# A change to a kernel

A Trainium2 kernel in raw Bass. Each change is traced through the code before it is run; then its result is given, and at the end why.

## The inputs

From the reference program:

~~~python
D_MODEL = 1024
BATCH = 1
SEQ = 1024
DEPTH = 1
GRID_W = 64
CTX_LEN = 256
H_A = 8
KV_A = 2
G_A = H_A // KV_A
DH_A = 64
WINDOW = 128
BLOCK = 128
BAND = BLOCK + 2 * WINDOW
H_B = 8
NOPE_B = 64
ROPE_B = 32
V_B = 64
Q_RANK = 384
KV_RANK = 256
MLA_SCALE = (NOPE_B + ROPE_B) ** -0.5
W_QA = H_A * DH_A
W_KA = KV_A * DH_A
W_VA = KV_A * DH_A
IN_WIDTHS = (W_QA, W_KA, W_VA, Q_RANK, KV_RANK, ROPE_B)
IN_DIM = sum(IN_WIDTHS)
SPLIT_POINTS = tuple(int(v) for v in np.cumsum(IN_WIDTHS)[:-1])
MIX_DIM = H_A * DH_A + H_B * V_B
N_EXPERTS = 16
CAP_FACTOR = 2
D_FF = 512
ROPE_BASE = 10000.0
EPS = 1e-6
CHUNK = 64
GDN_HEADS = 4
GDN_DK = 128
GDN_DV = 128
GDN_CONV = 4
ATT_HEADS = 8
ATT_DH = 64
ATT_BAND = 9
REL_CLIP = 128
D_FF_2 = 2816
FFN_CONV = 3
KEY_A = GDN_HEADS * GDN_DK
VAL_A = GDN_HEADS * GDN_DV
WIDTH_B = ATT_HEADS * ATT_DH
IN_SIZES = (KEY_A, KEY_A, VAL_A, VAL_A, GDN_HEADS, GDN_HEADS,
            WIDTH_B, WIDTH_B, WIDTH_B, D_MODEL, D_MODEL)
D_IN = sum(IN_SIZES)
def setup_inputs(seed=0):
    out = dict(first_inputs(seed))
    for name, value in second_inputs(seed + 1).items():
        if name != "x":
            out[name + "_2"] = value
    return out
def setup_inputs(seed=0):
    import zlib
    import numpy as np
    out = dict(_drawn_inputs(seed))
    spreads = {}
    factors = {'ctx': 2.696,
     'b_mod': 6.66,
     'norm_attn': 8.0,
     'norm_ffn': 6.896,
     'sink': 8.0,
     'q_norm': 8.0,
     'kv_norm': 8.0,
     'w_q_up': 2.856,
     'norm_mix_w_2': 4.714,
     'gdn_norm_w_2': 7.558,
     'norm_ffn_w_2': 13.36,
     'conv_ffn_b_2': 14.256,
     'norm_final_w_2': 7.48,
     'rel_bias_2': 3.419}
    for name, (base, spread) in spreads.items():
        noise = np.random.default_rng([zlib.crc32(name.encode()), seed]).standard_normal(out[name].shape)
        drawn = base * np.exp(spread * noise) if base else spread * noise
        out[name] = __import__('jax').numpy.asarray(drawn.astype(out[name].dtype))
    for name, factor in factors.items():
        out[name] = (out[name] * factor).astype(out[name].dtype)
    return out
~~~

## The kernel

This version passes the check below. Parts that the changes do not touch are left out, as marked.

~~~python
import numpy as np
import concourse.bass as bass
from concourse import mybir
F32 = mybir.dt.float32
BF16 = mybir.dt.bfloat16
U32 = mybir.dt.uint32
I32 = mybir.dt.int32
ALU = mybir.AluOpType
ACT = mybir.ActivationFunctionType
AX = mybir.AxisListType
P = 128
D = 1024
KD = D // P
SEQ, CTX = 1024, 256
NT, NC = SEQ // P, CTX // P
NK = NT + NC
BANK = 512
# ... lines 18 to 26 left out
NE, CAP, FF = 16, 128, 512
KF = FF // P
GH, GDK = 4, 128
# ... lines 30 to 36 left out
        self.eng, self.sem, self.n = eng, sem, 0
# ... lines 38 to 48 left out
        self.ps = nc.alloc_psum_tensor("banks", [P, 8 * BANK], F32)
# ... lines 50 to 52 left out
    def sem(self, name):
        self.mine.append(self.nc.alloc_semaphore(name))
        return self.mine[-1]
# ... lines 56 to 61 left out
    def area(self, name, at, *shape, dtype=F32, parts=P):
        n = int(np.prod(shape)) * (2 if dtype == BF16 else 4) // 4
        assert at + n <= self.words, (name, at, n, self.words)
        return self.nc.alloc_sbuf_tensor_at(name, [parts, *shape], dtype, offset=self.base + 4 * at)
    def bank(self, b, n=BANK):
        return self.ps[:, BANK * b:BANK * b + n]
# ... lines 68 to 104 left out
        last = nc.tensor.matmul(out[32 * (q % 4):32 * (q % 4) + 32, :], silu[:, q, :], w[:, q, :], start=q < 4, stop=q >= 4, skip_group_check=True)
# ... lines 106 to 109 left out
    cleared, silu, sums, copied, columns, link, scales = (c.sem(f"mod_{s}") for s in ("cleared", "silu", "sums", "copied", "columns", "link", "scales"))
    squared, rooted, inverted, normed, turned, by_act, by_dve = (
        c.sem(f"rows_{s}") for s in ("squared", "rooted", "inverted", "normed", "turned", "by_act", "by_dve"))
# ... lines 113 to 206 left out
    squared, rooted, inverted, normed, turned, by_act, by_dve = (
        c.sem(f"late_rows_{s}") for s in ("squared", "rooted", "inverted", "normed", "turned", "by_act", "by_dve"))
# ... lines 209 to 219 left out
    def factors(i):
        t0, n, q = groups[i]
        return (k.scale_a if t0 < NT else k.scale_ac)[:, q:q + 1], k.mod[:, q, t0 // NT:t0 // NT + 1]
# ... lines 223 to 413 left out
def project_latent(c, k, kr4, q_rope):
    nc = c.nc
    made, rotated, spread, act_out, dve_out, link = (c.sem(f"up_{s}") for s in ("made", "rotated", "spread", "out_act", "out_dve", "link"))
    PAIRS, SCALE = HB // 2, QKB ** -0.5
# ... lines 418 to 421 left out
    first = NT // 2
    def bank(n):
        return c.bank(n % 8)
# ... lines 425 to 525 left out
    scored, apart, negmax, exped, sunk, inverted, evened, turned, out_act, out_dve, mixed, taken, link = (
        c.sem(f"{name}_{s}") for s in ("scored", "apart", "negmax", "exped", "sunk", "inverted", "evened", "turned", "out_act", "out_dve",
                                       "mixed", "taken", "link"))
# ... lines 529 to 545 left out
        at = begin(u) + e * pitch(u) + a
# ... lines 547 to 551 left out
    def product(v):
        return c.bank(MIX)[:, 2 * P:3 * P]
    def turn_bank(g, m):
        at = BANK * (TURN + pieces[g][5])
# ... lines 556 to 707 left out
def attend_latent(c, k, name, heads, bufs, d):
    nc = c.nc
    late_made, late_out, apart, begun, scored, negmax, exped, evened, turned, out_act, out_dve, mixed, taken, link = (
        c.sem(f"{name}_{s}") for s in ("late_made", "late_out", "apart", "begun", "scored", "negmax", "exped", "evened", "turned", "out_act", "out_dve", "mixed", "taken", "link"))
# ... lines 712 to 719 left out
    def product():
        return c.bank(7, P)
    def place(p, i):
        return probT[:, p % 2, BANK * i:BANK * i + BANK]
    with nc.Block(no_gpsimd_drain=True) as block:
# ... lines 725 to 739 left out
        def _(pe):
            def score(p):
# ... lines 742 to 745 left out
                for a in range(0, W, CUT):
                    for e in range(2):
                        half = slice(64 * e, 64 * e + 64)
                        first = a in ((0, 256, 768), (0, 512))[e]
# ... lines 750 to 793 left out
            def mix(p):
                pe.wait_ge(out_act, 3 * p + ON_ACT[4])
                pe.wait_ge(out_dve, 2 * p + ON_DVE[3])
                for j in range(NK):
                    for e in range(2):
                        last = nc.tensor.matmul(product()[64 * e:64 * e + 64, :], heads[p].values[e][j],
                                                probT[:, p % 2, P * (NK * e + j):P * (NK * e + j) + P], start=j == 0, stop=j == NK - 1,
                                                skip_group_check=True)
# ... lines 802 to 883 left out
    F = k.F
    x_all, later_x = c.area("x_all", F, 4, D), c.area("x_later", F + 36096, 6, D)
    k.hT = c.area("hT", F + 10240, KD, SEQ)
# ... lines 887 to 967 left out
def mix_and_route(c, k, d):
    nc = c.nc
    product, first_out, combined, w_summed, rows_summed, squared, rooted, inverted, normed, turned, h_by_act, h_by_dve, logits = (
        c.sem(f"mix_{s}") for s in ("product", "first_out", "combined", "w_summed", "rows_summed", "squared", "rooted", "inverted", "normed",
# ... lines 972 to 974 left out
    xn_out, y_out, router_in = [c.sem(f"xn_out{i}") for i in range(4)], c.sem("x1_out"), c.sem("router_in")
    x1, xn, h2T, junk, stat = k.x1, k.xn, k.h2T, k.junk, k.stat
    aff, affT, vals, idxs, idxf, rev, cols, sel = k.route
    wg, wu, wd = k.expert_w
    chosen, rated, rows_out = c.sem("route_chosen"), c.sem("route_rated"), c.sem("route_rows_out")
    slab_in = [c.sem(f"gate_f_slab_in{i}") for i in range(2)]
    slab_summed, slab_out, gate_made, gate_out = (c.sem(f"gate_f_{s}") for s in ("summed", "copied", "made", "out"))
    NR = CAP // 8
    NPAIR, ORDER, COMBINED = NT // 2, (1, 5, 2, 6, 3, 7, 4), 10
    BANK_OF = {1: 0, 2: 0, 6: 1, 5: 2, 3: 3, 7: 1, 4: 3}
    B11, B12, B21, B22 = (k.w_out[half][:, 4 * low:4 * low + 4, :] for low in range(2) for half in range(2))
    T1, T2, T4 = k.mix_T12[:, 0], k.mix_T12[:, 1], k.mix_T4[:, :, :]
    def rows_of(t, low):
        return k.OT[:, 4 * low:4 * low + 4, P * t:P * t + P]
    def row_sums(p, i):
        return k.mix_S[:, p % 2, i]
    def factors(p, m):
        a, b = 2 * p, 2 * p + 1
        return {1: (rows_of(a, 0), B11), 2: (rows_of(a, 1), B21), 3: (row_sums(p, 2), B22), 4: (rows_of(b, 1), T4),
                5: (row_sums(p, 0), T1), 6: (row_sums(p, 1), T2), 7: (rows_of(b, 0), B12)}[m]
    def made(p, m):
        return 7 * p + ORDER.index(m) + 1
    def added(p, n):
        return COMBINED * p + n
# ... lines 999 to 1002 left out
    with nc.Block(no_gpsimd_drain=True) as block:
        @block.sync
        def _(sp):
# ... lines 1006 to 1009 left out
            def rows_out_of(t):
                sp.wait_ge(normed, t + 1)
                sp.dma_start(k.xn_dram[P * t:P * t + P, :], xn[:, t % 4, :]).then_inc(xn_out[t % 4], 16)
                sp.dma_start(k.y_dram[P * t:P * t + P, :], x1[:, t, :]).then_inc(y_out, 16)
            for t in range(NT - 2):
                rows_out_of(t)
            sp.wait_ge(product, 7 * NPAIR)
            for i in range(2):
                sp.dma_start(k.gate_slab[i][:, :, :], d["w_mod"][10 + i]).then_inc(slab_in[i], 16)
            sp.wait_ge(combined, COMBINED * NPAIR)
            sp.dma_start(wg[0][:, :, :], d["w_gate"][0]).then_inc(k.wg_in[0], 16)
# ... lines 1021 to 1033 stand in the diff
        def _(pool):
            pool.wait_ge(k.w_out_gated, KD)
            for p in range(NPAIR):
# ... lines 1037 to 1039 left out
                nc.gpsimd.tensor_tensor(row_sums(p, 0), rows_of(b, 0), rows_of(b, 1), ALU.add).then_inc(rows_summed, 1)
                pool.wait_ge(rows_summed, n + 1)
                nc.gpsimd.tensor_tensor(row_sums(p, 1), row_sums(p, 0), rows_of(a, 0), ALU.subtract).then_inc(rows_summed, 1)
                nc.gpsimd.tensor_tensor(rows_of(b, 0), rows_of(a, 0), rows_of(b, 0), ALU.subtract).then_inc(rows_summed, 1)
# ... lines 1044 to 1049 stand in the diff
            pool.wait_ge(chosen, 1)
            nc.gpsimd.indirect_dma_start(out=xn[:, 0, :], out_offset=None, in_=k.xn_dram,
                                         in_offset=bass.IndirectOffsetOnAxis(ap=k.idxT[:, 0:1], axis=0)).then_inc(k.gathered[0], 16)
        @block.tensor
        def _(pe):
            def mix(p, m):
                if m == 2:
                    pe.wait_ge(first_out, p + 1)
                elif m in (7, 4):
                    pe.wait_ge(combined, added(p, {7: 2, 4: 5}[m]))
                elif p:
# ... lines 1061 to 1063 left out
                if m in (5, 6, 7, 4):
                    pe.wait_ge(w_summed, {5: 1, 6: 2, 7: 3, 4: 4}[m])
                x, w = factors(p, m)
                for q in range(4):
                    last = nc.tensor.matmul(c.bank(BANK_OF[m]), x[:, q, :], w[:, q, :], start=q == 0 and m != 2, stop=q == 3,
                                            skip_group_check=True)
# ... lines 1070 to 1089 left out
            def pick(t):
                pe.wait_ge(rows_out, t + 1)
                nc.tensor.matmul(c.bank(6 + t // 4)[:, NE * (t % 4):NE * (t % 4) + NE], k.rated[:, t % 2, :], k.pick16[:, :], start=True, stop=True,
                                 skip_group_check=True).then_inc(logits, 1)
# ... lines 1094 to 1191 left out
        def _(dve):
            step = Chain(dve, link)
            def add(out, x, y, op, after):
                dve.wait_ge(combined, after)
                nc.vector.tensor_tensor(out, x, y, op).then_inc(combined, 1)
# ... lines 1197 to 1231 left out
            nc.vector.tensor_tensor(T2, B22, T1, ALU.subtract).then_inc(w_summed, 1)
            nc.vector.tensor_tensor(B12, B22, B12, ALU.subtract).then_inc(w_summed, 1)
            dve.wait_ge(w_summed, 2)
            nc.vector.tensor_tensor(T4, T2, B21, ALU.subtract).then_inc(w_summed, 1)
            low, high = slice(0, BANK), slice(BANK, D)
            for p in range(NPAIR):
# ... lines 1238 to 1245 left out
                dve.wait_ge(first_out, p + 1)
# ... lines 1247 to 1290 left out
            step(nc.vector.tensor_tensor(sel[:, 5, :], sel[:, 5, :], sel[:, 4, :], ALU.mult))
            step(nc.vector.scalar_tensor_tensor(k.idxT[:, :], sel[:, 5, :], 512.0, sel[:, 3, :], ALU.add, ALU.add))
            dve.sem_inc(chosen, 1)
# ... lines 1294 to 1321 stand in the diff
            sp.wait_ge(s["y_added"], 16 * (NE - 1))
            for t in range(PLACED):
                sp.dma_start(k.x2[:, t, :], k.y_dram[P * t:P * t + P, :]).then_inc(k.tile_in[t], 16)
        @block.gpsimd
        def _(pool):
# ... lines 1327 to 1332 left out
            for e in range(NE):
                if e + 4 < NE:
                    pool.wait_ge(s["x_turned"], e + 1)
# ... lines 1336 to 1338 left out
                pool.wait_ge(s["y_made"], 2 * (e + 1))
                if e:
                    pool.wait_ge(s["y_added"], 16 * e)
                nc.gpsimd.indirect_dma_start(out=k.y_dram, out_offset=bass.IndirectOffsetOnAxis(ap=k.idxT[:, e:e + 1], axis=0),
                                             in_=y[e % 2][:, :], in_offset=None, compute_op=ALU.add).then_inc(s["y_added"], 16)
        @block.tensor
        def _(pe):
# ... lines 1346 to 1384 stand in the diff
                    down(e - 1)
                turn_h(e)
            down(NE - 1)
        @block.scalar
        def _(act):
# ... lines 1390 to 1422 stand in the diff
                    dve.wait_ge(s["y_added"], 16 * (e - 1))
                for half in range(2):
# ... lines 1425 to 1440 stand in the diff
            nc.vector.tensor_scalar(k.places[:, :], k.places[:, :], k.last_slot[:, 0:1], None, ALU.is_equal)
            result(NE - 1)
def join_blocks(c, k, d, loads, x, xw, junk, stat, hT, w_z, w_ba, ring, ring_in, ba_rows, z, w_v, T, T3):
    nc = c.nc
    squared, weighed, weighed_sq, rooted, inverted, scaled, passed, rooted2, inverted2, normed, turned, by_act, by_dve = (
        c.sem(f"join_{s}") for s in ("squared", "weighed", "weighed_squared", "rooted", "inverted", "scaled", "passed", "rooted2", "inverted2",
                                     "normed", "turned", "by_act", "by_dve"))
    warmed, placed, joined = c.sem("join_warmed"), c.sem("join_placed"), c.sem("join_joined")
    last_y = k.moe[-1][(NE - 1) % 2]
    x_out, mix_in = [c.sem(f"x2_out{i}") for i in range(NT)], c.sem("norm_mix_in")
    rows_summed, ba_made, ba_out, ba_picked = c.sem("z_rows_summed"), c.sem("ba_made"), c.sem("ba_out"), c.sem("ba_picked")
    product, copied, gated, stored = (c.sem(f"z_{s}") for s in ("product", "copied", "weighed", "stored"))
    k.z_stored = stored
    B11, B12, B21, B22 = (hT[:, 4 * a:4 * a + 4, BANK * b:BANK * b + BANK] for a in range(2) for b in range(2))
    with nc.Block(no_gpsimd_drain=True) as block:
        @block.sync
        def _(sp):
            sp.dma_start(k.norm_mix[:, :], d["norm_mix"]).then_inc(mix_in, 16)
            for dst, src in loads:
                sp.dma_start(dst, src).then_inc(k.second_in, 16)
# ... lines 1461 to 1463 left out
            sp.wait_ge(k.y_added, 16 * NE)
            for t in range(PLACED, NT):
                sp.dma_start(x[:, t, :], k.y_dram[P * t:P * t + P, :]).then_inc(k.tile_in[t], 16)
            for t in range(NT):
                sp.wait_ge(scaled, t + 1)
                sp.dma_start(k.x_dram[P * t:P * t + P, :], x[:, t, :]).then_inc(x_out[t], 16)
            sp.wait_ge(turned, NT)
            sp.dma_start(w_v[:, :, :], d["w_vb"]).then_inc(k.w_v_in, 16)
            for t in range(NT):
                sp.wait_ge(gated, t + 1)
                sp.dma_start(k.z_dram[t], z[:, t]).then_inc(stored, 16)
            for t in range(NT):
                sp.wait_ge(x_out[t], 16)
# ... lines 1477 to 1483 left out
        def _(pool):
            for t in range(PLACED):
                pool.wait_ge(k.tile_in[t], 16 * 3)
            nc.gpsimd.indirect_dma_start(out=k.y_dram, out_offset=bass.IndirectOffsetOnAxis(ap=k.idxT[:, NE - 1:NE], axis=0),
                                         in_=last_y[:, :], in_offset=None, compute_op=ALU.add).then_inc(k.y_added, 16)
            pool.wait_ge(k.y_added, 16 * NE)
# ... lines 1490 to 1536 left out
        def _(dve):
            def add(t):
                dve.wait_ge(k.tile_in[t], 16 * 3)
                for half in range(2):
                    dve.wait_ge(placed, 2 * t + half + 1)
                    at = slice(BANK * half, BANK * half + BANK)
                    nc.vector.tensor_tensor(x[:, t, at], x[:, t, at], placed_at(t, half), ALU.add).then_inc(joined, 1)
            def first(t):
# ... lines 1545 to 1604 left out
        def _(pe):
# ... lines 1606 to 1615 left out
            def gate(t):
# ... lines 1617 to 1637 left out
            for t in range(NT):
# ... lines 1639 to 1641 left out
                if t == 5:
# ... lines 1643 to 1645 left out
                    for half in range(2):
                        for q in range(KD):
                            g = 32 * (q % 4)
                            last = nc.tensor.matmul(c.bank(6 + half)[g:g + 32, :], w_ba[:, q, :], hT[:, q, BANK * half:BANK * half + BANK],
                                                    start=q < 4, stop=q >= 4, skip_group_check=True)
                    last.then_inc(ba_made, 1)
                if t == 6:
                    pe.wait_ge(ba_out, 1)
                    for i in range(NT):
                        last = nc.tensor.matmul(c.bank(0)[:, 8 * i:8 * i + 8], ba_rows[:, i // 4, P * (i % 4):P * (i % 4) + P], k.pick8[:, :], start=True,
                                                stop=True, skip_group_check=True)
                    last.then_inc(ba_picked, 1)
def first_experts(c, k, d):
    nc, F = c.nc, k.F
    k.x1 = c.area("x1", F + 9216, NT, D)
    k.xn = c.area("xn", F + 17408, 4, D)
    k.h2T = c.area("h2T", F + 21504, 2, KD, P)
    at = F + 23552
# ... lines 1664 to 1668 left out
    k.junk = c.area("route_junk", k.rope_at, D)
    k.gate_slab, k.gate_part = [c.area(f"gate_slab{i}", F + a, KD, BANK) for i, a in enumerate((1024, 5120))], [c.area("gate_part0", k.silu_rows_at + 392, BANK),
                                                                                                         c.area("gate_part1", k.rope_at + D, BANK)]
    k.mix_T12, k.mix_T4 = c.area("w_out_sums", F + 5120, 2, 4, BANK), c.area("w_out_sums4", F + 25600, 4, BANK)
    k.mix_S, k.mix_part = c.area("OT_sums", F + 34560, 2, 3, 4, P), c.area("mix_part", F + 27648, 2, BANK)
    k.valT = c.area("valT", F + 37888, NE)
    k.idxT = c.area("idxT", F + 37904, NE, dtype=U32)
# ... lines 1676 to 1691 stand in the diff
    k.w_z, k.w_z_in = c.area("w_z", F + 5680, KD, 512), c.kept_sem("w_z_in")
    experts(c, k, d)
def layout_experts(x, a):
# ... lines 1695 to 1697 left out
    for n in ("w_gate", "w_up", "w_down"):
# ... lines 1699 to 1701 left out
class Filler:
    def __init__(self, c, k, hT, ring, stage, qkT, d, last_kept):
        self.c, self.k, self.hT, self.ring, self.stage, self.qkT, self.d = c, k, hT, ring, stage, qkT, d
        self.kept = last_kept
        self.product, self.copied = c.sem("side_product"), c.sem("side_copied")
# ... lines 1707 to 1710 left out
        at = max(self.points.values(), default=0)
# ... lines 1712 to 1714 left out
    def multiply(self, pe, key):
        nc = self.c.nc
        while self.n < self.points[key]:
            f, half, q = self.n // 16, self.n // 8 % 2, self.n % 8
            u = self.n // 8
            if q == 0:
                if half == 0:
                    pe.wait_ge(self.w_in[f % 2], 16 * (f // 2 + 1))
                if u >= 2:
                    pe.wait_ge(self.copied, u - 1)
            last = nc.tensor.matmul(self.c.bank(6 + half), self.ring[:, f % 2, q, :], self.hT[:, q, BANK * half:BANK * half + BANK],
                                    start=q == 0, stop=q == 7)
            if q == 7:
                last.then_inc(self.product, 1)
            self.n += 1
    def copy_out(self, act, key):
        nc = self.c.nc
        while 8 * (self.out + 1) <= self.points[key]:
            u = self.out
            f, half = u // 2, u % 2
            if f >= self.kept:
                to = self.qkT[:, f, BANK * half:BANK * half + BANK]
            else:
                to = self.stage[f % 2][:, BANK * half:BANK * half + BANK]
# ... lines 1739 to 1741 left out
            nc.scalar.activation(to, self.c.bank(6 + half), ACT.Identity, scale=self.k.qb_scale[:, f:f + 1]).then_inc(self.copied, 1)
# ... lines 1743 to 1750 left out
def delta_features(c, k, d, hT, w, w_in, qv, kT, v_tile, acc, u, sq, T, T3, S, part, rows, w_v):
    nc = c.nc
    rows_out, picked = c.sem("feat_rows_out"), c.sem("feat_picked")
    made, w_summed, first_out, corner_out, combined, tapped, conv, ready, squared, summed = (
        c.sem(f"feat_{s}") for s in ("product", "w_summed", "first_out", "corner_out", "combined", "tapped", "convolved", "ready", "squared",
                                     "summed"))
    K, N, H = 4, 6, BANK
    B11, B21, B22 = (hT[:, 4 * a:4 * a + 4, H * b:H * b + H] for a, b in ((0, 0), (1, 0), (1, 1)))
    T1, T2, T4 = (T[:, i, :, :] for i in range(3))
    BANK_OF = {1: 0, 6: 1, 7: 2, 2: 0, 5: 3, 3: 4, 4: 5}
    FREED = (None, 1, 2, 4, 5, 6)
    ORDER = (1, 6, 7, 2, 5, 3, 4)
# ... lines 1763 to 1770 left out
        flat, at = qv[:, :, :, :, :].rearrange("p h t r n -> p (h t r n)"), 2 * P * (NT * h + t0) - CHUNK
        last = 2 * P * (NT * h + NT - 1) + CHUNK
# ... lines 1773 to 1777 left out
    def product(f, m):
        return c.bank(BANK_OF[m])
    def factors(f, m):
        return {1: (block_of(f, 0, 0), B11), 2: (block_of(f, 0, 1), B21), 3: (sum_of(f, 2), B22), 4: (block_of(f, 1, 1), T4),
                5: (sum_of(f, 0), T1), 6: (sum_of(f, 1), T2), 7: (block_of(f, 1, 0), T3[:, :, :])}[m]
# ... lines 1783 to 1785 left out
        at = (2 * f + g) * K + K - 1 - j
        return k.conv_taps[:, at:at + 1]
    with nc.Block(no_gpsimd_drain=True) as block:
# ... lines 1789 to 1818 left out
        def _(pe):
            for f in range(N):
                pe.wait_ge(w_in[f % 2], 16 * (f // 2 + 1))
                for m in ORDER:
# ... lines 1823 to 1833 left out
                    for q in range(4):
                        last = nc.tensor.matmul(product(f, m), wt[:, q, :], x[:, q, :], start=q == 0 and m != 2, stop=q == 3,
                                                skip_group_check=True)
# ... lines 1837 to 1890 left out
        def _(dve):
# ... lines 1892 to 1898 left out
            for f in range(N):
                n = 6 * f
                upper, lower = u[:, 0, H:SEQ], (u[:, 1, 0:H], u[:, 1, H:SEQ])
# ... lines 1902 to 1919 left out
def delta_tokens(c, k, d, hT, w_v, v, qv, kT, v_tile, kd, kbg, vb, rows, fill):
    nc = c.nc
    rows_link = c.sem("first_rows_link")
    linear, exped, logged, gated, sums, exponents, scaled = (c.sem(f"gates_{s}") for s in ("linear", "exp", "log", "gate", "sums", "exponents",
                                                                                          "scaled"))
    copied, turned, used, stored, link = (c.sem(f"tokens_{s}") for s in ("copied", "turned", "used", "stored", "link"))
    product, k.v_stored = k.v_made, stored
    G = k.gates
    T = NT * GH
# ... lines 1929 to 2035 left out
def delta_inverse(c, k, qv, kT, kbg, vb, PT, w, fill, gates_turned):
    nc = c.nc
    spread, made, exps, exps_q, paired, at, placed, masked, one, base, t1, t1_out, z, sub, fin, uv_out, wt_out, link = (
        c.sem(f"inv_{s}") for s in ("spread", "made", "decay", "decay_q", "paired", "rows", "placed", "masked", "first", "base", "t1", "t1_out",
                                    "z", "sub", "final", "uv_out", "wt_out", "link"))
    gtri, gK, gQ, EK, EQ, LT, Lm, U, X, T = w
    LV, RING, C = 6, 4, CHUNK
    W = GH * C
    def bank(t, b, n=W):
        return c.bank(3 * (t % 2) + b, n)
# ... lines 2046 to 2059 left out
    with nc.Block(no_gpsimd_drain=True) as block:
# ... lines 2061 to 2092 left out
        def _(pe):
            for i, pair in enumerate(pairs):
                for t in pair:
# ... lines 2096 to 2102 left out
                    for h, r, rows in each_chunk():
                        tokens = slice(P * t + C * r, P * t + C * r + C)
# ... lines 2105 to 2274 left out
    sums, rooted, link, made, turned, out_act, out_dve = (c.sem(f"gnorm_{s}") for s in ("sums", "root", "link", "made", "turned", "out_act", "out_dve"))
    T = NT * GH
# ... lines 2277 to 2332 left out
def mix_branches(c, k, d, hT, aT, bT, big, small, S, T, Ta, Tb, part, pr, sig, w_o, x, slot, xn, norm_row, stat, junk, hT3, ffn_w, ffn_S, WT, copies):
    nc = c.nc
    G, N = 8, 16
    s_in = [c.sem(f"branch_s_in{i}") for i in range(2)]
    made, rows_summed, w_summed, first_out, corner_out, combined, opened, scaled, mixed = (
        c.sem(f"branch_{s}") for s in ("product", "rows_summed", "w_summed", "first_out", "corner_out", "combined", "opened", "scaled", "mixed"))
    w_o_in, row_in = [c.sem(f"w_out_2_in{i}") for i in range(2)], c.sem("norm_row_in")
    w_o_summed, t_summed, made_o, copied_o, added = (c.sem(f"out_{s}") for s in ("w_summed", "t_summed", "product", "copied", "added"))
    squared, rooted, inverted, normed, turned, by_act, by_dve = (
        c.sem(f"x3_{s}") for s in ("squared", "rooted", "inverted", "normed", "turned", "by_act", "by_dve"))
    stored = [c.sem(f"x3_stored{n}") for n in range(NT)]
    H = BANK
    BANK_OF = {1: 0, 6: 1, 7: 2, 2: 0, 5: 3, 3: 4, 4: 5}
    FREED = (None, 1, 2, 4, 5, 6)
    ORDER = (1, 6, 7, 2, 5, 3, 4)
# ... lines 2348 to 2350 left out
        src = hT if g < G else aT if g < 12 else bT
        n = kt(g)
        return [src[:, n * a:n * a + n, H * b:H * b + H] for a in range(2) for b in range(2)]
    def row_sums(g):
        return [(T if g < G else Ta if g < 12 else Tb)[:, i, :, :] for i in range(3)]
# ... lines 2356 to 2369 left out
    def product(g, m):
        return c.bank((6 * g + BANK_OF[m]) % 8)
    def factors(g, m):
        B11, B12, B21, B22 = blocks(g)
        T1, T2, T4 = row_sums(g)
        return {1: (block_of(g, 0, 0), B11), 2: (block_of(g, 0, 1), B21), 3: (sum_of(g, 2), B22), 4: (block_of(g, 1, 1), T4),
                5: (sum_of(g, 0), T1), 6: (sum_of(g, 1), T2), 7: (block_of(g, 1, 0), B12)}[m]
    def ready(g, m):
        return 7 * g + ORDER.index(m) + 1
    PAIRS, USED = NT // 2, 10
# ... lines 2380 to 2387 left out
    def tokens(i, half):
        t = i + PAIRS * half
        return slice(P * t, P * t + P)
# ... lines 2391 to 2610 left out
            def add(g, f):
                at = 2 * (g - 12) + f
                dve.wait_ge(scaled, 2 * (g - G) + f + 1)
                nc.vector.tensor_tensor(sig[:, at, :], sig[:, at, :], sig[:, 8 + at, :], ALU.add).then_inc(mixed, 1)
# ... lines 2615 to 2711 left out
def ffn_up(c, k, d, hT, raw, L1, L2, X2, act, acc, u, corners, T, part, chain, down):
    nc = c.nc
    NP, H, Q, ENDING, SUMMED, RING = NF2 // 2, BANK, BANK // 2, 4, 6, 8
    w_in = k.ffn_in
    w_summed = k.ffn_summed
    made, rows_summed, first_out, corner_out, chained, combined, tapped, conv, silu, done, stored = (
        c.sem(f"ffn_{s}") for s in ("product", "rows_summed", "first_out", "corner_out", "chained", "combined", "tapped", "convolved",
                                    "silu", "done", "stored"))
    down_summed = k.down_summed = c.sem("ffn_down_summed")
    B11, B12, B21, B22 = (hT[:, 4 * a:4 * a + 4, H * b:H * b + H] for a in range(2) for b in range(2))
    T1, T2, T4 = (T[:, i, :, :] for i in range(3))
    flat = lambda x: x.rearrange("p q n -> p (q n)")
    MADE, COMBINED, SPLIT = 23, 29, (6, 7, 3, 4)
    ORDER, FIRST_ORDER = (1, 6, 2, 7, 5, 3, 4), (1, 2, 6, 5, 7, 3, 4)
# ... lines 2726 to 2736 left out
    def added(p, m, n):
        return COMBINED * p + ADDED_AT[m] + n
# ... lines 2739 to 2758 left out
        b, half = {1: (0, 0), 6: (0, 0), 7: (0, 0), 2: (1, 0), 5: (1, 1), 3: (2, 0), 4: (2, 1)}[n]
# ... lines 2760 to 3054 left out
def ffn_down(c, k, d, act_rows, last_rows, w, sums, x, stat, junk, out):
    nc = c.nc
    RING, N, H, READY, SUMMED, ENDING = 8, NF2 // 2, BANK, 4, 6, 4
    w_in = k.down_in
    used, a_summed, b_summed, made, added, squared, meaned, rooted, inverted, scaled, stored = (
        c.sem(f"down_{s}") for s in ("used", "a_summed", "b_summed", "product", "added", "squared", "mean", "root", "inverse", "scaled",
                                     "stored"))
# ... lines 3062 to 3139 left out
            def multiply(s, t):
                p, j = s // N, s % N
                return nc.tensor.matmul(c.bank(4 * (p % 2) + t), stationary_of(s)[:, P * t:P * t + P], w[s % RING][:, 0, :],
                                        start=j == 0, stop=j == N - 1)
# ... lines 3144 to 3167 left out
            def add(p, t):
                if p == 0:
                    for a in (0, 1):
                        dve.wait_ge(k.tile_in[4 * a + t], 16 * k.turn_down)
                else:
                    dve.wait_ge(added, added_upto(p - 1, t))
                dve.wait_ge(made, 4 * p + t + 1)
                for a, b, op in PRODUCTS[p][4]:
                    to = x[:, 4 * a + t, H * b:H * b + H]
                    nc.vector.tensor_tensor(to, to, c.bank(4 * (p % 2) + t), op).then_inc(added, 1)
# ... lines 3178 to 3226 left out
def second_block(c, k, d, out):
    nc = c.nc
    at = [k.F2]
# ... lines 3230 to 3250 left out
    A = at[0]
# ... lines 3252 to 3257 left out
    hT = c.area("hT2", A, KD, SEQ)
    M = A + 8192
# ... lines 3260 to 3266 left out
    T, T3 = c.area("feat_rows", M + 32832, 3, 4, BANK), c.area("feat_rows3", M + 16384, 4, BANK)
# ... lines 3268 to 3280 left out
    H = GH * CHUNK
# ... lines 3282 to 3341 left out
    X, R = A + 6144, M + 18432
    L1 = [first_sums, c.area("ffn_w_sums1", R + 6144, 3, 2, 4, P)]
    L2 = [[c.area(f"ffn_split_sums{i}{g}", R + 6144 * i + 3072 + 1536 * g, 3, 2, 2, P) for g in range(2)] for i in range(2)]
    T, X2 = c.area("ffn_row_sums", A, 3, 4, BANK), c.area("ffn_split_rows", X, 4, 3, 2, BANK // 2)
    U = R + 12288
# ... lines 3347 to 3358 left out
    down = [c.area(f"down_ring{i}", at, 2, BANK) for i, at in enumerate([A + 2048, A + 3072, A, A + 1024, A + 4096, A + 5120, X + 4096, X + 5120])]
# ... lines 3360 to 3518 left out
~~~

## The check

Each version is built for the chip and then run in the instruction-level simulator with its race detector on. The run must end, and the outputs must be finite and agree with the reference within bounds. A version can fail by a data race, a semaphore race, a deadlock, NaN or inf, wrong values, a read of memory that it has not written, or a refusal by the build. The simulator fills memory that was never written with NaN and refuses most reads of bytes that still belong to an earlier tile.

## Change 1, to the kernel above

~~~diff
--- before.py
+++ after.py
@@ -1021,13 +1021,12 @@
             for t in range(NT - 2, NT):
                 rows_out_of(t)
             sp.dma_start(wu[0][:, :, :], d["w_up"][0]).then_inc(k.wg_in[0], 16)
+            sp.wait_ge(y_out, 16 * NT)
             sp.dma_start(wd[0][:, :, :], d["w_down"][0]).then_inc(k.wd_in[0], 16)
+            sp.wait_ge(slab_summed, 2)
             sp.dma_start(wg[1][:, :, :], d["w_gate"][1]).then_inc(k.wg_in[1], 16)
             sp.dma_start(wu[1][:, :, :], d["w_up"][1]).then_inc(k.wg_in[1], 16)
-            sp.wait_ge(slab_summed, 1)
             sp.dma_start(wd[1][:, :, :], d["w_down"][1]).then_inc(k.wd_in[1], 16)
-            sp.wait_ge(slab_summed, 2)
-            sp.wait_ge(y_out, 16 * NT)
             for i in range(4):
                 sp.wait_ge(xn_out[i], 16 * (NT // 4))
         @block.gpsimd
@@ -1044,6 +1043,15 @@
                 pool.wait_ge(rows_summed, n + 2)
                 nc.gpsimd.tensor_tensor(row_sums(p, 2), rows_of(a, 1), row_sums(p, 1), ALU.subtract).then_inc(rows_summed, 1)
             pool.wait_ge(rows_summed, 4 * NPAIR)
+            pool.wait_ge(combined, COMBINED * NPAIR)
+            pool.wait_ge(k.wg_in[0], 32)
+            S1, S2, S4 = (k.expert_T[0][:, i] for i in range(3))
+            nc.gpsimd.tensor_tensor(S1, wu[0][:, 0:4, :], wg[0][:, 0:4, :], ALU.subtract).then_inc(k.first_summed, 1)
+            pool.wait_ge(k.first_summed, 1)
+            nc.gpsimd.tensor_tensor(S2, wu[0][:, 4:8, :], S1, ALU.subtract).then_inc(k.first_summed, 1)
+            nc.gpsimd.tensor_tensor(wu[0][:, 0:4, :], wu[0][:, 4:8, :], wu[0][:, 0:4, :], ALU.subtract).then_inc(k.first_summed, 1)
+            pool.wait_ge(k.first_summed, 2)
+            nc.gpsimd.tensor_tensor(S4, wg[0][:, 4:8, :], S2, ALU.subtract).then_inc(k.first_summed, 1)
             pool.wait_ge(turned, NT)
             for i in range(4):
                 pool.wait_ge(xn_out[i], 16 * (NT // 4))
@@ -1294,28 +1302,47 @@
 PLACED = 4
 def experts(c, k, d):
     nc = c.nc
-    names = ("x_turned", "hidden", "h_turned", "down", "x_by_act", "x_by_dve", "silu", "gated", "h_out", "y_made", "y_added")
-    s = {n: c.sem(f"moe_{n}") for n in names if n != "y_added"}
+    names = ("x_turned", "x_out", "rows_summed", "w_summed", "product", "first_out", "combined", "silu", "gated", "h_turned", "h_out", "down", "y_made")
+    s = {n: c.sem(f"moe_{n}") for n in names}
     s["y_added"], s["numbers_in"], s["slot_known"] = k.y_added, c.sem("moe_numbers_in"), c.sem("moe_slot_known")
     gathered = k.gathered
     x, xT, act_out, h, hT, y = k.moe
     wg, wu, wd = k.expert_w
+    T1, T2, T4 = 0, 1, 2
+    Q, HALF = BANK // 2, P // 2
+    ORDER, COMBINED = (1, 3, 2, 6, 5, 7, 4), 6
+    first, v, upper, lower, corner = k.expert_first[:, :], *(k.expert_chain[:, i, :] for i in range(4))
+    S1, S2, S4 = (k.expert_S[:, i, :, :] for i in range(3))
+    def tokens(e, a, b):
+        return xT[:, e % 2, 4 * b:4 * b + 4, HALF * a:HALF * a + HALF]
+    def factors(e, m):
+        T = k.expert_T[e % 2]
+        return {1: (tokens(e, 0, 0), wg[e % 2][:, 0:4, :]), 2: (tokens(e, 0, 1), wg[e % 2][:, 4:8, :]), 3: (S4, wu[e % 2][:, 4:8, :]),
+                4: (tokens(e, 1, 1), T[:, T4]), 5: (S1, T[:, T1]), 6: (S2, T[:, T2]), 7: (tokens(e, 1, 0), wu[e % 2][:, 0:4, :])}[m]
+    def product(m):
+        bank, half = {1: (2, 0), 2: (2, 0), 4: (2, 1), 3: (3, 0), 6: (3, 1), 5: (7, 0), 7: (7, 1)}[m]
+        return c.bank(bank)[:, Q * half:Q * half + Q]
+    def made(e, m):
+        return 7 * e + ORDER.index(m) + 1
+    def added(e, n):
+        return COMBINED * e + n
     with nc.Block(no_gpsimd_drain=True) as block:
         @block.sync
         def _(sp):
+            def gate_up_weights(e):
+                sp.wait_ge(s["product"], 7 * (e - 1))
+                sp.dma_start(wg[e % 2][:, :, :], d["w_gate"][e]).then_inc(k.wg_in[e % 2], 16)
+                sp.dma_start(wu[e % 2][:, :, :], d["w_up"][e]).then_inc(k.wg_in[e % 2], 16)
             for e in range(4):
                 sp.wait_ge(gathered[e], 16)
-            sp.dma_start(wg[2][:, :, :], d["w_gate"][2]).then_inc(k.wg_in[2], 16)
-            sp.dma_start(wu[2][:, :, :], d["w_up"][2]).then_inc(k.wg_in[2], 16)
-            sp.dma_start(wd[2][:, :, :], d["w_down"][2]).then_inc(k.wd_in[2], 16)
             sp.dma_start(k.norm_rows[:, :], d["norm_final"]).then_inc(k.norm_rows_in, 16)
-            for e in range(3, NE):
-                sp.wait_ge(s["hidden"], e - 2)
-                sp.dma_start(wg[e % 3][:, :, :], d["w_gate"][e]).then_inc(k.wg_in[e % 3], 16)
-                sp.dma_start(wu[e % 3][:, :, :], d["w_up"][e]).then_inc(k.wg_in[e % 3], 16)
-                sp.wait_ge(s["down"], e - 2)
-                sp.dma_start(wd[e % 3][:, :, :], d["w_down"][e]).then_inc(k.wd_in[e % 3], 16)
-            sp.wait_ge(s["hidden"], NE - 1)
+            gate_up_weights(2)
+            for e in range(2, NE):
+                if e + 1 < NE:
+                    gate_up_weights(e + 1)
+                sp.wait_ge(s["down"], e - 1)
+                sp.dma_start(wd[e % 2][:, :, :], d["w_down"][e]).then_inc(k.wd_in[e % 2], 16)
+            sp.wait_ge(s["product"], 7 * NE)
             sp.dma_start(k.w_z[:, :, :], d["w_z"]).then_inc(k.w_z_in, 16)
             sp.wait_ge(s["down"], NE - 1)
             sp.dma_start(k.places[:, :], d["numbers"]).then_inc(s["numbers_in"], 16)
@@ -1346,39 +1373,56 @@
             def turn_x(e):
                 pe.wait_ge(gathered[e % 4], 16 * (e // 4 + 1))
                 if e:
-                    pe.wait_ge(s["x_by_dve"], e)
-                    pe.wait_ge(s["x_by_act"], e)
+                    pe.wait_ge(s["x_out"], e)
                 for q in range(KD):
                     last = nc.tensor.transpose(c.ps[:, P * q:P * q + P], x[:, e % 4, P * q:P * q + P], k.ident[:, :])
                 last.then_inc(s["x_turned"], 1)
-            def gate_up(e):
-                pe.wait_ge(k.wg_in[e % 3], 32 * (e // 3 + 1))
-                pe.wait_ge(s["x_by_dve"], e + 1)
-                pe.wait_ge(s["x_by_act"], e + 1)
+            def multiply(e, m):
+                if m == 1:
+                    pe.wait_ge(k.wg_in[e % 2], 32 * (e // 2 + 1))
+                    pe.wait_ge(s["x_out"], e + 1)
+                    if e:
+                        pe.wait_ge(s["silu"], 2 * e - 1)
+                if m == 2:
+                    pe.wait_ge(s["first_out"], e + 1)
+                elif m == 3:
+                    pe.wait_ge(s["rows_summed"], 4 * e + 4)
+                elif m in (5, 6, 7, 4):
+                    if e:
+                        pe.wait_ge(s["w_summed"], 8 * (e - 1) + {5: 2, 6: 4, 7: 6, 4: 8}[m])
+                    else:
+                        pe.wait_ge(k.first_summed, {5: 1, 6: 2, 7: 3, 4: 4}[m])
+                if e and m in (3, 6, 5, 7, 4):
+                    pe.wait_ge(s["combined"], added(e - 1, {6: 1, 3: 3, 7: 4, 5: 5, 4: 6}[m]))
+                xs, w = factors(e, m)
+                for q in range(4):
+                    for g in range(2):
+                        last = nc.tensor.matmul(product(m)[HALF * g:HALF * g + HALF, :], xs[:, q, :], w[:, q, Q * g:Q * g + Q],
+                                                start=q == 0 and m != 2, stop=q == 3, skip_group_check=True)
+                last.then_inc(s["product"], 1)
+            def turn_h(e):
+                pe.wait_ge(s["gated"], 2 * e + 2)
                 if e:
-                    pe.wait_ge(s["gated"], e)
-                for b, w in ((2, wg), (3, wu)):
-                    for q in range(KD):
-                        last = nc.tensor.matmul(c.bank(b), xT[:, e % 2, q, :], w[e % 3][:, q, :], start=q == 0, stop=q == KD - 1)
-                last.then_inc(s["hidden"], 1)
-            def turn_h(e):
-                pe.wait_ge(s["gated"], e + 1)
-                for f in range(KF):
-                    last = nc.tensor.transpose(c.ps[:, 4 * BANK + P * f:4 * BANK + P * f + P], h[:, P * f:P * f + P], k.ident[:, :])
+                    pe.wait_ge(s["h_out"], 2 * e)
+                for a in range(2):
+                    for j in range(2):
+                        at = 4 * BANK + P * (2 * a + j)
+                        last = nc.tensor.transpose(c.ps[:, at:at + P], h[:, a, P * j:P * j + P], k.ident[:, :])
                 last.then_inc(s["h_turned"], 1)
             def down(e):
-                pe.wait_ge(k.wd_in[e % 3], 16 * (e // 3 + 1))
-                pe.wait_ge(s["h_out"], e + 1)
+                pe.wait_ge(k.wd_in[e % 2], 16 * (e // 2 + 1))
+                pe.wait_ge(s["h_out"], 2 * e + 2)
                 if e:
                     pe.wait_ge(s["y_made"], 2 * e)
                 for half in range(2):
                     for f in range(KF):
-                        last = nc.tensor.matmul(c.bank(5 + half), hT[:, f, :], wd[e % 3][:, f, BANK * half:BANK * half + BANK],
+                        last = nc.tensor.matmul(c.bank(5 + half), hT[:, f, :], wd[e % 2][:, f, BANK * half:BANK * half + BANK],
                                                 start=f == 0, stop=f == KF - 1)
                 last.then_inc(s["down"], 1)
             turn_x(0)
             for e in range(NE):
-                gate_up(e)
+                for m in ORDER:
+                    multiply(e, m)
                 if e + 1 < NE:
                     turn_x(e + 1)
                 if e:
@@ -1390,33 +1434,70 @@
             def turned(e):
                 act.wait_ge(s["x_turned"], e + 1)
                 if e >= 2:
-                    act.wait_ge(s["hidden"], e - 1)
-                for q in range(4, 8):
+                    act.wait_ge(s["product"], 7 * (e - 1))
+                for q in range(KD):
                     last = nc.scalar.activation(xT[:, e % 2, q, :], c.ps[:, P * q:P * q + P], ACT.Identity,
                                                 scale=k.scale_f[:, q:q + 1], bias=k.mod[:, 16 + q, 0:1])
-                last.then_inc(s["x_by_act"], 1)
-            turned(0)
-            for e in range(NE):
-                act.wait_ge(s["hidden"], e + 1)
-                if e:
-                    act.wait_ge(s["gated"], e)
-                nc.scalar.activation(act_out[:, :], c.bank(2), ACT.Silu).then_inc(s["silu"], 1)
-                if e + 1 < NE:
-                    turned(e + 1)
+                last.then_inc(s["x_out"], 1)
+            def hidden_out(e):
                 act.wait_ge(s["h_turned"], e + 1)
                 if e:
                     act.wait_ge(s["down"], e)
-                nc.scalar.activation(hT[:, :, :], c.bank(4).rearrange("p (f n) -> p f n", f=KF), ACT.Identity).then_inc(s["h_out"], 1)
+                for a in range(2):
+                    src = c.ps[:, 4 * BANK + Q * a:4 * BANK + Q * a + Q].rearrange("p (j s n) -> p s j n", j=2, s=2)
+                    to = hT[:, :, HALF * a:HALF * a + HALF].rearrange("p (s j) n -> p s j n", s=2)
+                    nc.scalar.activation(to, src, ACT.Identity).then_inc(s["h_out"], 1)
+            turned(0)
+            for e in range(NE):
+                if e:
+                    hidden_out(e - 1)
+                act.wait_ge(s["product"], made(e, 1))
+                if e:
+                    act.wait_ge(s["combined"], added(e - 1, 1))
+                nc.scalar.activation(first, product(1), ACT.Identity).then_inc(s["first_out"], 1)
+                act.wait_ge(s["product"], made(e, 2))
+                if e:
+                    act.wait_ge(s["gated"], 2 * e - 1)
+                nc.scalar.activation(act_out[:, 0, :], product(2), ACT.Silu).then_inc(s["silu"], 1)
+                act.wait_ge(s["combined"], added(e, 6))
+                if e:
+                    act.wait_ge(s["gated"], 2 * e)
+                nc.scalar.activation(act_out[:, 1, :], lower, ACT.Silu).then_inc(s["silu"], 1)
+                if e + 1 < NE:
+                    turned(e + 1)
+            hidden_out(NE - 1)
         @block.vector
         def _(dve):
-            def turned(e):
-                dve.wait_ge(s["x_turned"], e + 1)
-                if e >= 2:
-                    dve.wait_ge(s["hidden"], e - 1)
-                for q in range(4):
-                    last = nc.vector.tensor_scalar(xT[:, e % 2, q, :], c.ps[:, P * q:P * q + P], k.scale_f[:, q:q + 1],
-                                                   k.mod[:, 16 + q, 0:1], ALU.mult, ALU.add)
-                last.then_inc(s["x_by_dve"], 1)
+            def row_sums(e):
+                X11, X12, X21, X22 = (tokens(e, a, b) for a in range(2) for b in range(2))
+                dve.wait_ge(s["x_out"], e + 1)
+                if e:
+                    dve.wait_ge(s["product"], 7 * e)
+                nc.vector.tensor_tensor(S1, X21, X22, ALU.add).then_inc(s["rows_summed"], 1)
+                dve.wait_ge(s["rows_summed"], 4 * e + 1)
+                nc.vector.tensor_tensor(S2, S1, X11, ALU.subtract).then_inc(s["rows_summed"], 1)
+                nc.vector.tensor_tensor(X21, X11, X21, ALU.subtract).then_inc(s["rows_summed"], 1)
+                dve.wait_ge(s["rows_summed"], 4 * e + 2)
+                nc.vector.tensor_tensor(S4, X12, S2, ALU.subtract).then_inc(s["rows_summed"], 1)
+            def weight_sum(e, i):
+                if e == NE:
+                    return
+                T, n, q = k.expert_T[e % 2], 8 * (e - 1), 2 * (i % 2)
+                near, far = slice(q, q + 2), slice(4 + q, 6 + q)
+                if i == 0:
+                    dve.wait_ge(k.wg_in[e % 2], 32 * (e // 2 + 1))
+                    if e >= 2:
+                        dve.wait_ge(s["product"], 7 * (e - 1))
+                if i in (2, 3):
+                    dve.wait_ge(s["w_summed"], n + i - 1)
+                if i in (6, 7):
+                    dve.wait_ge(s["w_summed"], n + i - 3)
+                out, a, b = ((T[:, T1, near], wu[e % 2][:, near, :], wg[e % 2][:, near, :]), (T[:, T2, near], wu[e % 2][:, far, :], T[:, T1, near]),
+                             (wu[e % 2][:, near, :], wu[e % 2][:, far, :], wu[e % 2][:, near, :]),
+                             (T[:, T4, near], wg[e % 2][:, far, :], T[:, T2, near]))[i // 2]
+                nc.vector.tensor_tensor(out, a, b, ALU.subtract).then_inc(s["w_summed"], 1)
+            def add(out, a, b):
+                nc.vector.tensor_tensor(out, a, b, ALU.add).then_inc(s["combined"], 1)
             def result(e):
                 dve.wait_ge(s["down"], e + 1)
                 if e >= 2:
@@ -1425,16 +1506,48 @@
                     at = slice(BANK * half, BANK * half + BANK)
                     nc.vector.scalar_tensor_tensor(y[e % 2][:, at], c.bank(5 + half), k.valT[:, e:e + 1], k.gate_f[:, at],
                                                    ALU.mult, ALU.mult).then_inc(s["y_made"], 1)
-            turned(0)
+            row_sums(0)
             for e in range(NE):
-                dve.wait_ge(s["silu"], e + 1)
+                if e >= 2:
+                    result(e - 2)
+                for i in range(3):
+                    weight_sum(e + 1, i)
+                dve.wait_ge(s["first_out"], e + 1)
+                dve.wait_ge(s["product"], made(e, 6))
+                add(v, first, product(6))
+                weight_sum(e + 1, 3)
+                dve.wait_ge(s["product"], made(e, 5))
+                dve.wait_ge(s["combined"], added(e, 1))
+                if e:
+                    dve.wait_ge(s["gated"], 2 * e - 1)
+                add(upper, v, product(5))
+                dve.wait_ge(s["combined"], added(e, 2))
+                add(upper, upper, product(3))
+                weight_sum(e + 1, 4)
+                dve.wait_ge(s["product"], made(e, 7))
+                if e:
+                    dve.wait_ge(s["silu"], 2 * e)
+                add(lower, v, product(7))
+                dve.wait_ge(s["combined"], added(e, 4))
+                if e:
+                    dve.wait_ge(s["gated"], 2 * e)
+                add(corner, lower, product(5))
+                weight_sum(e + 1, 5)
+                dve.wait_ge(s["product"], made(e, 4))
+                add(lower, lower, product(4))
+                dve.wait_ge(s["silu"], 2 * e + 1)
+                dve.wait_ge(s["combined"], added(e, 3))
                 if e:
                     dve.wait_ge(s["h_turned"], e)
-                nc.vector.tensor_tensor(h[:, :], c.bank(3), act_out[:, :], ALU.mult).then_inc(s["gated"], 1)
+                nc.vector.tensor_tensor(h[:, 0, :], upper, act_out[:, 0, :], ALU.mult).then_inc(s["gated"], 1)
+                weight_sum(e + 1, 6)
+                dve.wait_ge(s["silu"], 2 * e + 2)
+                dve.wait_ge(s["combined"], added(e, 5))
+                nc.vector.tensor_tensor(h[:, 1, :], corner, act_out[:, 1, :], ALU.mult).then_inc(s["gated"], 1)
                 if e + 1 < NE:
-                    turned(e + 1)
-                if e:
-                    result(e - 1)
+                    row_sums(e + 1)
+                weight_sum(e + 1, 7)
+            result(NE - 2)
             nc.vector.tensor_copy(k.last_slot[:, :], k.idxT[:, NE - 1:NE]).then_inc(s["slot_known"], 1)
             dve.wait_ge(s["numbers_in"], 16)
             dve.wait_ge(s["slot_known"], 1)
@@ -1676,16 +1789,19 @@
     k.xn_dram = nc.dram_tensor("xn_rows", (SEQ, D), F32).ap()
     k.y_dram = nc.dram_tensor("expert_sums", (SEQ, D), F32).ap()
     k.norm_rows_in = c.kept_sem("norm_rows_in")
-    k.wg_in, k.wd_in = [c.sem(f"wg_in{i}") for i in range(3)], [c.sem(f"wd_in{i}") for i in range(3)]
-    k.expert_w = ([c.area(f"expert_wg{i}", F + a, KD, FF) for i, a in enumerate((25600, 38832, 5120))],
-                  [c.area(f"expert_wu{i}", F + a, KD, FF) for i, a in enumerate((29696, 42928, 9216))],
-                  [c.area(f"expert_wd{i}", F + a, KF, D) for i, a in enumerate((33792, 1024, 13312))])
+    k.wg_in, k.wd_in = [c.sem(f"wg_in{i}") for i in range(2)], [c.sem(f"wd_in{i}") for i in range(2)]
+    k.expert_w = ([c.area(f"expert_wg{i}", F + a, KD, FF) for i, a in enumerate((38832, 5120))],
+                  [c.area(f"expert_wu{i}", F + a, KD, FF) for i, a in enumerate((42928, 9216))],
+                  [c.area(f"expert_wd{i}", F + a, KF, D) for i, a in enumerate((13312, 1024))])
+    k.expert_T, k.first_summed = [c.area(f"expert_T{i}", F + 25600 + 6144 * i, 3, 4, FF) for i in range(2)], c.sem("moe_first_summed")
     k.gathered = [c.sem(f"moe_gathered{i}") for i in range(4)]
     mix_and_route(c, k, d)
     gate = k.gate_a_at
     k.y_added, k.places, k.last_slot = c.kept_sem("moe_y_added"), c.area("places", F + 13872, PLACED * P), c.area("last_slot", F + 37920, 1)
-    k.moe = (k.xn, c.area("expert_xT", F + 21504, 2, KD, P), c.area("expert_silu", gate, FF),
-             c.area("expert_h", gate + 512, FF), c.area("expert_hT", k.silu_rows_at, KF, P),
+    k.expert_first, k.expert_chain = c.area("expert_first", k.silu_rows_at + 512, BANK // 2), c.area("expert_chain", F, 4, BANK // 2)
+    k.expert_S = c.area("expert_S", F + 37952, 3, 4, P // 2)
+    k.moe = (k.xn, c.area("expert_xT", F + 21504, 2, KD, P), c.area("expert_silu", gate, 2, FF // 2),
+             c.area("expert_h", gate + 512, 2, FF // 2), c.area("expert_hT", k.silu_rows_at, KF, P),
              [c.area("expert_y0", F + 23552, D), c.area("expert_y1", F + 24576, D)])
     k.norm_rows = k.tmp
     k.x2 = c.area("x2", c.words - NT * D, NT, D)
~~~

### Trace

1. Hunks in order.
- Sync tail of `mix_and_route`: `y_out` wait moves before `wd[0]`, `slab_summed` 2 before `wg[1]`.
- Pool: four sums of expert 0's weights into `expert_T[0]` and in place in `wu[0]`, counted by `first_summed`.
- `experts`: helpers; products in halves of banks 2, 3, 7; weight slots 3 to 2; sync reordered.
- PE: `multiply`, `turn_h`, `down` rewritten (banks 2, 3, 7; 4; 5, 6).
- ACT: all of `turned`, `first`, two Silu halves, `hidden_out`.
- DVE: `row_sums`, `weight_sum`, six `add`s, two gating products, later `result`.
- Areas: weights, `expert_T`, `expert_first`, `expert_chain`, `expert_S`, `expert_silu`, `expert_h`.

2. Layout, words from F: `wd1` 1024–5120, `wg1` to 9216, `wu1` to 13312, `wd0` to 17408, `T0` 25600–31744, `T1` to 37888, `expert_S` 37952–38720, `wg0` 38832–42928, `wu0` to 47024. These do not meet each other, nor `valT`, `idxT` or `last_slot` (37888–37921). `x2` begins at `c.words - 8192`, and the area assert makes that at least F+38832, so it misses `expert_S`. It may meet `wg0`/`wu0`, whose last user is expert 14, and sync loads it after `y_added` 240, which covers that expert. `places` lies in `wd0`, loaded after `down` 15, while expert 15 uses `wd1`. `expert_chain` at F..F+1024: the owner of those words is in omitted lines; the location of `k.gate_f` is not printed either, so this cannot be closed.

3. Early loads. `x1` is 9216–17408, under `wu1` and `wd0`; `y_out` 128 comes first, and each store there follows `normed`. `gate_slab1` is 5120–9216, under `wg1`, covered by `slab_summed` 2; `gate_slab0` under `wd1` too. `mix_T4` and `mix_part` lie under `T0`; Pool waits `combined` 40. What lay at 38832 before is unseen; `wg[0]` now goes there after `combined` 40 but before the last `normed`.

4. Is the algebra right? T1 = wu_near − wg_near, T2 = wu_far − T1, T3 = wu_far − wu_near in place, and T4 = wg_far − T2 is the usual T4 negated, so adding product 4 is right. S1 = X21+X22, S2 = S1−X11, X21 becomes X11−X21, S4 = X12−S2. Then 1+2 is gate for the first 64 tokens, v+5+3 is up for them, v+7+4 gate and v+7+5 up for the rest. The last three agree with the names `upper`, `lower`, `corner`.

5. Layout of h: partition 64g+t, column 128j+n holds feature 256g+128j+n. `turn_h` places it at 128(2a+j)+64s+t; `hidden_out` maps (j s n) to hT chunk 2s+j, token 64a+t. The map is consistent.

6. Written bits. Product 1 starts bank 2, 3 starts bank 3 and 2 adds onto 1 without start; bank 2 was not cleared between. 6 clears bank 3's bits after 3 has ended, 7 clears bank 7's after 5, 4 clears bank 2's after 2. The Trainium skill's PSUM page says only bits go, not data, so finished sums survive. The two g halves write partitions 0–63 and 64–127, different quadrants.

7. Counts. `weight_sum` for e uses n = 8(e−1): i=2 waits n+1, i=3 n+2, i=6 n+3, i=7 n+4, the matching T part each time. PE waits 2, 4, 6, 8 for 5, 6, 7, 4. Trip e=0 uses `first_summed` 1..4, and Pool issues in that order. Operands: each add has at most one PSUM input, and Pool touches SBUF only.

8. Deadlock? Trip e=1: PE products need `wg_in[1]` 32, already issued; `first_out` 2 needs `hidden_out(0)`, which needs `h_turned` 1 from `turn_h(0)` at the end of trip 0. `turn_x(2)` needs `x_out` 2, ACT trip 0. `down(0)` needs `h_out` 2. Middle e=8: `gate_up_weights(9)` needs product 56, given after expert 7, after the wait on `down` 6 (expert 5, PE trip 6). `result(6)` on DVE trip 8 needs `down` 7, PE trip 7. Last: `down(15)` needs `y_made` 30 from `result(14)` after the loop, and `result(14)` needs `down` 15 from PE trip 15. No cycle.

9. SBUF reuse. `first` waits `combined` added(e−1,1); `lower` waits `silu` 2e; `act_out` halves wait `gated` 2e−1 and 2e; S waits `product` 7e; xT slot waits `product` 7(e−1). Each closes.

10. PSUM bank reuse. Can PE write a bank while another engine reads it? Bank 3: the first DVE read waits `made(e, 6)`, and 6 is later in order than 3, so both writes have ended; the next expert's 6 comes after its 3, which waits added(e−1,3). Closed. Bank 2 into the next expert: m=1 waits `x_out` e+1, issued by ACT after its wait on `added(e, 6)`, so product 4 has been read. Closed.

11. Bank 7: 5 is half 0, 7 is half 1, written back to back. DVE: `dve.wait_ge(s["product"], made(e, 5))`, then `add(upper, v, product(5))` over 128 partitions. What holds m=7 until that read ends? Its waits are `w_summed` 8(e−1)+6, or `first_summed` 3, and `added(e - 1, 4)`. For e=1: `w_summed` 6 and `combined` 4, both from DVE's trip 0. For e=0: `first_summed` 3 only. None concerns the read of trip e. So PE may write half 1 while DVE reads half 0, in all four quadrants. The PSUM page says disjoint columns of one bank × quadrant still collide.

12. Bank 2 within one expert: ACT reads `product(2)` after `made(e, 2)` = 7e+3; m=4 writes half 1 of bank 2 with waits `w_summed` and added(e−1,6). No wait on `silu` 2e+1 there, so this pair is unordered as well; 6, 5 and 7 lie between, which makes an actual overlap less likely than in bank 7.

13. Weighing. Arithmetic, counts, bits and slot reuse hold on the printed lines. Two bank-sharing pairs have no order: product 7 against the first read of product 5, and product 4 against the Silu of product 2. The first recurs in all 16 trips, and PE runs straight from 5 into 7 while DVE is released by 5, unless DVE's weight sums delay it. Bytes are disjoint, so only a check by bank sees it; the values otherwise look right. The unseen owner of F..F+1024 is the second risk. The forecast is a PSUM bank conflict, first on bank 7.

Verdict before the run: it fails with a data race (chance of passing: 36 in 100).

### Result

The version failed with a data race.

~~~text
PsumBankConflict: PSUM bank conflict (core 0): PE WRITE(banks) and the earlier Activation READ(banks) both use PSUM bank 2, partitions 0-31, and nothing orders them: the earlier instruction is Activation instruction #542 and engine PE is only synchronized with Activation instructions through #541.
Prior Instruction I-10310 : ACT Activation wait:S[moe_product]>=3 out=[dt.float32@expert_silu_8524_set:[[512, 128], [1, 256]]] in=[dt.float32@banks_set+1024:[[4096, 128], [1, 256]], 0, 1, 0] func=ActivationFunctionType.Silu  update:S[moe_silu]++1
Current Instruction I-8818 :  PE Matmult wait:S[moe_first_summed]>=4 out=[dt.float32@banks_set+1280:[[4096, 64], [1, 256]]] in=[dt.float32@expert_T0_7546_set+4096:[[6144, 128], [1, 256]], dt.float32@expert_xT_8523_set+576:[[2048, 128], [1, 64]]] start_tensor_calc=True stop_tensor_calc=False tile_size=(128, 64) tile_position=(0, 0) 
~~~

## Trying a fix

Step 12 found it: `banks+1280` with `moe_first_summed` 4 is expert 0's product 4, and the read at `banks+1024` after `moe_product` 3 is the Silu of product 2. PE needs `silu` 2e+1 there, and `combined` 2 of this trip before step 11's product 7.

~~~diff
--- before.py
+++ after.py
@@ -1395,4 +1395,8 @@
                 if e and m in (3, 6, 5, 7, 4):
                     pe.wait_ge(s["combined"], added(e - 1, {6: 1, 3: 3, 7: 4, 5: 5, 4: 6}[m]))
+                if m == 7:
+                    pe.wait_ge(s["combined"], added(e, 2))
+                if m == 4:
+                    pe.wait_ge(s["silu"], 2 * e + 1)
                 xs, w = factors(e, m)
                 for q in range(4):
~~~

Product 4 now follows the Silu read, and product 7 the first read of product 5; the second read already waits for product 7. Neither awaited instruction needs a later product of its trip, and no count changes, so no cycle arises. Banks 3, 4, 5 and 6 close on their existing waits. What remains is the unseen owner of the words at F under `expert_chain`, and other areas whose earlier owners are left out. Chance of passing: 80 in 100.

The patched version passed the check.

The run confirms that the two added waits leave no conflict, race or deadlock; the patched version was not run on a chip. The patch cures the fault and gives up the overlap of product 4 with the Silu of product 2, and of product 7 with the first read of product 5; since `combined` counts DVE's adds in order, product 7 now also follows the first add, which reads bank 3. The layout in halves stays. The wait before product 7 was not tested alone. The forecast's doubt over areas whose earlier owners are left out cannot be closed on the printed lines; the run found no fault there.

## Why change 1 failed

The deciding rule is the PSUM page's in the Trainium skill: guard by bank × quadrant, since accesses of two engines to disjoint columns of one bank × quadrant still collide. Before the change, banks 2 and 3 were each read only after `hidden` e+1, when all of the expert's writes there had ended, and rewritten only after `gated`. On a chip the page gives `PSUM_COLLISION` and mostly wrong read data when the two overlap; whether they do for this pair is timing, not run.

The trace in hindsight. Step 12 holds the reported pair. The waits that it lists for m = 4 hold only for e ≥ 1; in the reported trip, e = 0, the one wait inside that call is `first_summed` 4. Step 13 ranked the pair second and is false in "first on bank 7": the message names bank 2. It is also false in counting two unordered pairs. DVE's read of product 4 waits for `made(e, 4)` but not for `silu` 2e+1, so it was unordered against ACT's read of product 2 in the same bank, and two reads collide too. The wait before product 4 orders that pair through the PE. Likely DVE was still held in its sums before reading product 5, so PE reached m = 4 first.

Step 10 has an index slip: "`x_out` e+1, issued by ACT after its wait on `added(e, 6)`"; `turned(e)` follows the wait on `added(e-1, 6)`. Its closure stands.

Step 11's bank 7 pair is real by the code, though no message named it; the patched version orders it with `added(e, 2)`. Step 2's doubt over F..F+1024 rested on left-out lines; the patched version keeps that placement and passed.

To carry over. When a rewrite packs two products into halves of one PSUM bank on the same quadrants, check for each half that every read of it by the other engine is ordered against the PE's write of the other half, before it or after it, in the same trip and not only the previous one; for 3 and 6 in bank 3 the first read is ordered after both writes. Where two engines read the halves, their reads need an order as well.
